# Splitting the GLA decay-level score matmuls in `heads` from three paired stages into six single-level stages

A Trainium2 kernel in raw Bass, reviewed for correctness before it was run.

## The reference

~~~python
import jax, jax.numpy as jnp
from jax import lax
import numpy as np
D_MODEL = 1024
BATCH = 1
SEQ = 1024
DEPTH = 1
CHUNK = 64
Q_BLOCK = 128
HEAD_DIM = 64
SB_WIDTH = 3 * D_MODEL // 8
SB_HEADS = SB_WIDTH // HEAD_DIM
RW_WIDTH = 3 * D_MODEL // 8
RW_HEADS = RW_WIDTH // HEAD_DIM
RW_DECAY_RANK = 32
RW_A_RANK = 32
RW_GATE_RANK = 64
RW_GN_EPS = 64e-5
RW_SPLIT = (RW_WIDTH, RW_WIDTH, RW_WIDTH, RW_DECAY_RANK, RW_A_RANK, RW_GATE_RANK)
RW_IN_WIDTH = sum(RW_SPLIT)
GLA_VAL_WIDTH = D_MODEL // 4
GLA_KEY_WIDTH = GLA_VAL_WIDTH // 2
GLA_DV = 64
GLA_HEADS = GLA_VAL_WIDTH // GLA_DV
GLA_DK = GLA_KEY_WIDTH // GLA_HEADS
GLA_GATE_RANK = 16
GLA_GATE_NORMALIZER = 16.0
GLA_SPLIT = (GLA_KEY_WIDTH, GLA_KEY_WIDTH, GLA_VAL_WIDTH, GLA_GATE_RANK, GLA_VAL_WIDTH)
GLA_IN_WIDTH = sum(GLA_SPLIT)
MIX_WIDTH = SB_WIDTH + RW_WIDTH + GLA_VAL_WIDTH
IN_WIDTH = 3 * SB_WIDTH + RW_IN_WIDTH + GLA_IN_WIDTH
D_FF = 4 * D_MODEL
EPS = 1e-6
kernel_name = 'hybrid_sb_rwkv7_gla_block'
def split_sizes(t, sizes):
    idx = [int(i) for i in np.cumsum(sizes)[:-1]]
    return jnp.split(t, idx, axis=-1)
def rmsnorm(x, gain):
    xf = x.astype(jnp.float32)
    y = xf * lax.rsqrt(jnp.mean(xf * xf, axis=-1, keepdims=True) + EPS)
    return (y * gain.astype(jnp.float32)).astype(x.dtype)
def head_rmsnorm(o, gain, n_heads):
    B, T, C = o.shape
    oh = o.reshape(B, T, n_heads, C // n_heads)
    return rmsnorm(oh, gain.reshape(n_heads, C // n_heads)).reshape(B, T, C)
def token_shift(p, mu):
    prev = jnp.pad(p, ((0, 0), (1, 0), (0, 0)))[:, :-1]
    return p + (prev - p) * mu
def stick_breaking_attention(q, k, v):
    B, T, C = q.shape
    H = SB_HEADS
    Dh = C // H
    n_blk = T // Q_BLOCK
    qh = q.reshape(B, n_blk, Q_BLOCK, H, Dh).transpose(1, 0, 2, 3, 4)
    kh = k.reshape(B, T, H, Dh)
    vh = v.reshape(B, T, H, Dh)
    key_pos = jnp.arange(T)
    scale = Dh ** -0.5
    def block(args):
        q_blk, blk = args
        z = jnp.einsum('bqhd,bkhd->bhqk', q_blk, kh).astype(jnp.float32) * scale
        q_pos = blk * Q_BLOCK + jnp.arange(Q_BLOCK)
        mask = key_pos[None, :] < q_pos[:, None]
        log_1m_beta = jnp.where(mask, jax.nn.log_sigmoid(-z), 0.0)
        between = lax.cumsum(log_1m_beta, axis=3, reverse=True) - log_1m_beta
        weights = jnp.where(mask, jnp.exp(jax.nn.log_sigmoid(z) + between), 0.0)
        return jnp.einsum('bhqk,bkhd->bqhd', weights.astype(vh.dtype), vh)
    out = lax.map(block, (qh, jnp.arange(n_blk)))
    return out.transpose(1, 0, 2, 3, 4).reshape(B, T, C)
def rwkv7_time_mix(rw_in, mu, w0, w_up, a0, a_up, g_up, k_k, k_a, r_k, gn_g, gn_b):
    B, T, _ = rw_in.shape
    H, N = RW_HEADS, HEAD_DIM
    f32 = jnp.float32
    r, k, v, wd, ad, gd = split_sizes(token_shift(rw_in, mu), RW_SPLIT)
    log_w = -jax.nn.softplus(-(w0 + jnp.tanh(wd) @ w_up).astype(f32)) - 0.5
    decay = jnp.exp(-jnp.exp(log_w))
    a = jax.nn.sigmoid((a0 + ad @ a_up).astype(f32))
    g = jax.nn.sigmoid(gd) @ g_up
    def heads(t):
        return t.astype(f32).reshape(B, T, H, N)
    kk = heads(k * k_k)
    kk = kk * lax.rsqrt(jnp.maximum(jnp.sum(kk * kk, axis=-1, keepdims=True), 1e-12))
    k_mod = k.astype(f32) * (1.0 + (a - 1.0) * k_a)
    rh, kh, vh, wh, ah = heads(r), heads(k_mod), heads(v), heads(decay), heads(a)
    a_vec = -kk
    b_vec = kk * ah
    def step(S, inp):
        r_t, w_t, k_t, v_t, a_t, b_t = inp
        sa = jnp.einsum('bhvk,bhk->bhv', S, a_t)
        S = S * w_t[:, :, None, :] + sa[..., None] * b_t[:, :, None, :] + v_t[..., None] * k_t[:, :, None, :]
        return S, jnp.einsum('bhvk,bhk->bhv', S, r_t)
    xs = tuple(t.transpose(1, 0, 2, 3) for t in (rh, wh, kh, vh, a_vec, b_vec))
    S0 = jnp.zeros((B, H, N, N), f32)
    _, y = lax.scan(step, S0, xs)
    y = y.transpose(1, 0, 2, 3)
    mean = jnp.mean(y, axis=-1, keepdims=True)
    var = jnp.mean(jnp.square(y - mean), axis=-1, keepdims=True)
    yn = (y - mean) * lax.rsqrt(var + RW_GN_EPS) * gn_g.astype(f32).reshape(H, N) + gn_b.astype(f32).reshape(H, N)
    bonus = jnp.sum(rh * kh * r_k.astype(f32).reshape(H, N), axis=-1, keepdims=True) * vh
    out = (yn + bonus).reshape(B, T, H * N) * g.astype(f32)
    return out.astype(rw_in.dtype)
def gla_linear_attention(q, k, v, gd, g, gate_up, gate_b, norm_g):
    B, T, _ = q.shape
    H, DK, DV, C = GLA_HEADS, GLA_DK, GLA_DV, CHUNK
    nc = T // C
    f32 = jnp.float32
    log_alpha = jax.nn.log_sigmoid((gd @ gate_up + gate_b).astype(f32)) / GLA_GATE_NORMALIZER
    def chunks(t, d):
        return t.astype(f32).reshape(B, nc, C, H, d).transpose(1, 0, 3, 2, 4)
    qc = chunks(q, DK) * (DK ** -0.5)
    kc, vc, lc = chunks(k, DK), chunks(v, DV), chunks(log_alpha, DK)
    causal = jnp.tril(jnp.ones((C, C), dtype=bool))
    def step(S, inp):
        q_c, k_c, v_c, la_c = inp
        b = jnp.cumsum(la_c, axis=2)
        o_inter = jnp.einsum('bhtk,bhkv->bhtv', q_c * jnp.exp(b), S)
        diff = b[:, :, :, None, :] - b[:, :, None, :, :]
        decay = jnp.exp(jnp.where(causal[:, :, None], diff, -jnp.inf))
        scores = jnp.einsum('bhtk,bhsk,bhtsk->bhts', q_c, k_c, decay)
        o_intra = jnp.einsum('bhts,bhsv->bhtv', scores, v_c)
        b_last = b[:, :, -1:, :]
        S = S * jnp.exp(b_last)[:, :, 0, :, None] + jnp.einsum('bhsk,bhsv->bhkv', k_c * jnp.exp(b_last - b), v_c)
        return S, o_inter + o_intra
    S0 = jnp.zeros((B, H, DK, DV), f32)
    _, o = lax.scan(step, S0, (qc, kc, vc, lc))
    o = o.transpose(1, 0, 3, 2, 4).reshape(B, T, H * DV)
    o = head_rmsnorm(o, norm_g, H) * jax.nn.silu(g.astype(f32))
    return o.astype(q.dtype)
def setup_inputs(seed: int = 0) -> dict:
    key = jax.random.key(seed)
    ks = jax.random.split(key, 26)
    f32 = jnp.float32
    L = DEPTH
    def nrm(k, shape, scale):
        return jax.random.normal(k, shape, f32) * scale
    def gain(k, shape):
        return 1.0 + 0.05 * jax.random.normal(k, shape, f32)
    return {
        'x': nrm(ks[0], (BATCH, SEQ, D_MODEL), 1.0),
        'pre_mix_g': gain(ks[1], (L, D_MODEL)),
        'w_in': nrm(ks[2], (L, D_MODEL, IN_WIDTH), D_MODEL ** -0.5),
        'sb_norm_g': gain(ks[3], (L, SB_WIDTH)),
        'rw_mu': jax.random.uniform(ks[4], (L, RW_IN_WIDTH), f32, 0.2, 0.8),
        'rw_w0': jax.random.uniform(ks[5], (L, RW_WIDTH), f32, -5.0, 1.0),
        'rw_w_up': nrm(ks[6], (L, RW_DECAY_RANK, RW_WIDTH), 0.5 * RW_DECAY_RANK ** -0.5),
        'rw_a0': nrm(ks[7], (L, RW_WIDTH), 0.1),
        'rw_a_up': nrm(ks[8], (L, RW_A_RANK, RW_WIDTH), 0.5 * RW_A_RANK ** -0.5),
        'rw_g_up': nrm(ks[9], (L, RW_GATE_RANK, RW_WIDTH), RW_GATE_RANK ** -0.5),
        'rw_k_k': 0.85 + 0.05 * jax.random.normal(ks[10], (L, RW_WIDTH), f32),
        'rw_k_a': gain(ks[11], (L, RW_WIDTH)),
        'rw_r_k': nrm(ks[12], (L, RW_WIDTH), 0.1),
        'rw_gn_g': gain(ks[13], (L, RW_WIDTH)),
        'rw_gn_b': nrm(ks[14], (L, RW_WIDTH), 0.01),
        'gla_gate_up': nrm(ks[15], (L, GLA_GATE_RANK, GLA_KEY_WIDTH), GLA_GATE_RANK ** -0.5),
        'gla_gate_b': nrm(ks[16], (L, GLA_KEY_WIDTH), 0.5),
        'gla_norm_g': gain(ks[17], (L, GLA_VAL_WIDTH)),
        'w_out': nrm(ks[18], (L, MIX_WIDTH, D_MODEL), MIX_WIDTH ** -0.5),
        'post_mix_g': gain(ks[19], (L, D_MODEL)),
        'pre_ffn_g': gain(ks[20], (L, D_MODEL)),
        'w_ff1': nrm(ks[21], (L, D_MODEL, D_FF), D_MODEL ** -0.5),
        'w_ff2': nrm(ks[22], (L, D_FF, D_MODEL), D_FF ** -0.5),
        'post_ffn_g': gain(ks[23], (L, D_MODEL)),
    }
def reference(x, pre_mix_g, w_in, sb_norm_g, rw_mu, rw_w0, rw_w_up, rw_a0, rw_a_up, rw_g_up,
              rw_k_k, rw_k_a, rw_r_k, rw_gn_g, rw_gn_b, gla_gate_up, gla_gate_b, gla_norm_g,
              w_out, post_mix_g, pre_ffn_g, w_ff1, w_ff2, post_ffn_g):
    for l in range(DEPTH):
        h = rmsnorm(x, pre_mix_g[l])
        proj = h @ w_in[l]
        sb_in, rw_in, gla_in = split_sizes(proj, (3 * SB_WIDTH, RW_IN_WIDTH, GLA_IN_WIDTH))
        sb_q, sb_k, sb_v = split_sizes(sb_in, (SB_WIDTH, SB_WIDTH, SB_WIDTH))
        o_sb = head_rmsnorm(stick_breaking_attention(sb_q, sb_k, sb_v), sb_norm_g[l], SB_HEADS)
        o_rw = rwkv7_time_mix(rw_in, rw_mu[l], rw_w0[l], rw_w_up[l], rw_a0[l], rw_a_up[l], rw_g_up[l],
                              rw_k_k[l], rw_k_a[l], rw_r_k[l], rw_gn_g[l], rw_gn_b[l])
        g_q, g_k, g_v, g_gd, g_g = split_sizes(gla_in, GLA_SPLIT)
        o_gla = gla_linear_attention(g_q, g_k, g_v, g_gd, g_g, gla_gate_up[l], gla_gate_b[l], gla_norm_g[l])
        mixed = jnp.concatenate([o_sb, o_rw, o_gla], axis=-1) @ w_out[l]
        x = x + rmsnorm(mixed, post_mix_g[l])
        h = rmsnorm(x, pre_ffn_g[l])
        ff = jnp.square(jax.nn.relu(h @ w_ff1[l])) @ w_ff2[l]
        x = x + rmsnorm(ff, post_ffn_g[l])
    return x
_drawn_inputs = setup_inputs
def setup_inputs(seed=0):
    import zlib
    import numpy as np
    out = dict(_drawn_inputs(seed))
    spreads = {}
    factors = {'rw_w_up': 5.736,
     'rw_a0': 3.247,
     'rw_k_k': 4.828,
     'rw_k_a': 3.16,
     'rw_gn_g': 3.516,
     'rw_gn_b': 8.0,
     'gla_norm_g': 4.149}
    for name, (base, spread) in spreads.items():
        noise = np.random.default_rng([zlib.crc32(name.encode()), seed]).standard_normal(out[name].shape)
        drawn = base * np.exp(spread * noise) if base else spread * noise
        out[name] = __import__('jax').numpy.asarray(drawn.astype(out[name].dtype))
    for name, factor in factors.items():
        out[name] = (out[name] * factor).astype(out[name].dtype)
    return out
~~~

## The kernel before

This version passed the check below.

Parts that the change does not touch are left out, as marked.

~~~python
from contextlib import ExitStack
import concourse.bass as bass
from concourse import mybir
ALU = mybir.AluOpType
ACT = mybir.ActivationFunctionType
AX = mybir.AxisListType
F32 = mybir.dt.float32
F32R = mybir.dt.float32r
U32 = mybir.dt.uint32
P = 128
D = 1024
T = 1024
KB = D // P
TB = T // P
HALF = 512
NH = T // HALF
SBW = 384
RWW = 384
PAIRS = 3
IN_W = 3216
MIX = 1024
DFF = 4096
EPS = 1e-6
EXP_LN = "natural_log_exp_and_others"
GN_EPS = 64e-5
C = 64
SB_Q, SB_K, SB_V = 0, 384, 768
RW_R, RW_K, RW_V, RW_LOW = 1152, 1536, 1920, 2304
GLA_Q, GLA_K, GLA_V, GLA_GD, GLA_G = 2432, 2560, 2688, 2944, 2960
PARAMS = (("pre_mix_g", 8), ("sb_norm_g", 3), ("rw_w0", 3), ("rw_a0", 3), ("rw_k_k", 3), ("rw_k_a", 3),
          ("rw_r_k", 3), ("rw_gn_g", 3), ("rw_gn_b", 3), ("rw_mu", 10), ("gla_gate_b", 1), ("gla_norm_g", 2))
RW_COLS = ("w0", "a0", "k_k", "k_a", "r_k", "gn_g", "gn_b", "mu_r", "mu_k", "mu_v")
# ... lines 33 to 38 left out
COL, NCOL = param_columns()
class Region:
# ... lines 41 to 44 left out
    def sb(self, name, shape, dt=F32):
        return self.stack.enter_context(self.nc.sbuf_tensor(f"{self.tag}_{name}", shape, dt))
    def bank(self, name, cols=HALF):
        return self.stack.enter_context(self.nc.psum_tensor(f"{self.tag}_ps_{name}", [P, cols], F32))
    def sem(self, name):
        got = self.semaphores.enter_context(self.nc.semaphore(f"{self.tag}_{name}"))
# ... lines 51 to 66 left out
SB_MASKS = ("same64", "never", "later", "later_only")
FAR = 1e30
KEYS, KCOLS = P - 1, TB * P + 16
USED = TB * P + 2 + T - TB * KEYS
class Early:
    AT = 104 * 256
# ... lines 73 to 92 left out
def front(nc, con, args, proj, mixed, levels_d, early_pair, left):
    ident, col = con["ident"], con["col"]
    NG, NU, W, JC = 2, 6, 256, 4
    UN = T // W
    WID = PAIRS * W
    HW = WID // 2
    NC = PAIRS * JC
    NB = NG * NU
    DECAY = 0.6065306597126334
    B16, B8 = 16, 8
    PACKED = ("up16", "up64", "upd64", "low32", "low64", "same16")
    LAST = UN - 1
    RW_BLOCKS = ([(RW_LOW, 9)] + [(RW_K + p * P, 3 + p) for p in range(PAIRS)]
                 + [(RW_R + p * P, p) for p in range(PAIRS)] + [(RW_V + p * P, 6 + p) for p in range(PAIRS)])
    OTHER = [(n * P, P) for n in range(RW_R // P)] + [(GLA_Q + n * P, P) for n in range(6)] + [(GLA_Q + 6 * P, 16)]
    NRW, NO = len(RW_BLOCKS), len(OTHER)
    HALF_BLOCKS = NRW + NO
    BLOCKS = []
# ... lines 111 to 113 left out
    NBL = len(BLOCKS)
    XH = HALF // P
    FIRST_TURN = NRW + 4
    FILL = {"p1": (6,), "p2": (6,), "p3": (16,), "p4": (21,), "p5": (3,), "p6": (3,),
# ... lines 118 to 123 left out
    PREP = ("p1", "p2", "p3", "p4", "p5", "p6")
# ... lines 125 to 137 left out
    with ExitStack() as st:
# ... lines 139 to 151 left out
        AT, BT, KT, RT = [(even[n], odd[n]) for n in ("at", "bt", "kt", "rt")]
# ... lines 153 to 159 left out
        NS = JC + 1
# ... lines 161 to 170 left out
        diag_d = nc.dram_tensor("rw_diagonal_blocks", [P, NB, B16], F32, kind="Internal").ap()
        back_d = nc.dram_tensor("rw_inverted_blocks", [P, NB, B16], F32, kind="Internal").ap()
        QT, MT, KW = [slots[n][:].rearrange("p h u c -> p (h u) c") for n in ("s0", "lo32", "lo64")]
# ... lines 174 to 184 left out
        F = [r.bank(f"F{n}") for n in range(2)]
        K = [r.bank(f"K{n}") for n in range(4)]
        S = [r.bank(f"S{n}") for n in range(2)]
# ... lines 188 to 206 left out
        def pair(ap, p):
            return ap[:, p * W:(p + 1) * W]
        def side(p):
            return S[p // 2][:, (p % 2) * W:(p % 2) * W + W]
        def blocks6(ap):
            return ap[:, 0:HW].rearrange("p (u c) -> p u c", c=C)
        ORDER = ("xd", "ak", "rb", "rk", "ld", "wv", "z32", "rt16", "r32", "rt32", "z64", "r64")
# ... lines 214 to 217 left out
        TURN = {"a": K[0:2], "b": S, "k": K[0:2], "v": S}
        Y1, Y2 = K[0:2], K[2:4]
        CH = [slice(C * n, C * n + C) for n in range(2)]
        def chunk(n):
            return slice(C * n, C * n + C)
        def turn_bank(g):
# ... lines 224 to 228 left out
        MADE = 5 + 6 + 12
        CONSTS = 12 + 7 + len(PACKED) + 1 + len(SB_MASKS) + 3 + PAIRS
# ... lines 231 to 248 left out
        SB_BLOCKS = RW_R // P
# ... lines 250 to 261 left out
        def _(sp):
# ... lines 263 to 284 left out
            def trip(i):
                sp.wait_ge(s("diag"), i * NG + NG)
                sp.dma_start(diag_d, diag[:]).then_inc(s("diag_out"), 16)
                sp.wait_ge(s("diag_out"), i * 16 + 16)
                for n in range(P // B16):
# ... lines 290 to 392 left out
        def _(act):
# ... lines 394 to 469 left out
            def early(k):
                for n, dst, bias in (("w", sw, "w0"), ("a", sa, "a0")):
# ... lines 472 to 474 left out
                    for p in range(PAIRS):
                        act.activation(pair(dst, p), side(p), ACT.Sigmoid, bias=param(bias, p)).then_inc(s("sig_" + n), 1)
                    if k:
                        serve(k - 1, "e" if n == "w" else "f")
# ... lines 479 to 651 left out
        def _(dve):
# ... lines 653 to 793 left out
            def invert(i):
# ... lines 795 to 806 left out
                R, N = corners(inverse[:]), corners(mine[:])
# ... lines 808 to 863 left out
            def diagonal_sums(k):
                own = kk[:].rearrange("p (h u c) -> p h u c", h=NG, u=NU)
                for h in range(NG):
                    dve.wait_ge(s("t_xd"), k * NG + h + 1)
                    dve.tensor_reduce(diag[:, NU * h:NU * h + NU, :], own[:, h].rearrange("p j (n c) -> p j c n", c=B16),
                                      AX.X, ALU.add).then_inc(s("diag"), 1)
            def core(i):
                nxt = i < LAST
# ... lines 872 to 884 left out
                def add_to_r(name, before):
                    for h in range(NG):
                        grp("m_" + name, h)
                        grp("t_" + before, h)
                        R = slots["R"][:, h]
# ... lines 890 to 1037 left out
        def _(pe):
# ... lines 1039 to 1115 left out
            def bonuses(k):
# ... lines 1117 to 1121 left out
                for p in range(PAIRS):
                    m = pe.matmul(side(p), same_r[:, p, :], pair(sa, p), start=True, stop=True)
                m.then_inc(s("bonus_mm"), 1)
            def turn(n, k):
# ... lines 1126 to 1129 left out
                if n == "b":
                    pe.wait_ge(s("bonus_made"), k + 1)
                if n in "kv":
                    pe.wait_ge(s("nat_a" if n == "k" else "nat_b"), k * 2 + 2)
                for h in range(2):
# ... lines 1135 to 1138 left out
            def norm(i):
# ... lines 1140 to 1148 left out
                m.then_inc(s("back"), 1)
            def gate(i):
                pe.wait_ge(s("affine"), (i + 1) * PAIRS)
                for p in range(PAIRS):
                    m = pe.matmul(side(p), ups[64:128, p * P:(p + 1) * P], low[64:128, i * W:(i + 1) * W],
                                  start=True, stop=True)
                m.then_inc(s("gate_mm"), 1)
            def products(name, left, right):
                for u in range(NU):
                    for h in range(NG):
                        for c in range(2):
                            ts = chunk(2 * u + c)
                            m = pe.matmul(bank_of(name, h)[CH[c], chunk(u)], left[CH[h], ts], right[CH[h], ts],
                                          start=True, stop=True)
                        if u == NU - 1:
                            m.then_inc(s("m_" + name), 1)
            def core(i):
# ... lines 1166 to 1175 left out
                def square(name, left, right, needs):
                    n = ORDER.index(name)
                    for h in range(NG):
# ... lines 1179 to 1181 left out
                        for u in range(NU):
                            for c in range(2):
                                m = pe.matmul(bank_of(name, h)[CH[c], chunk(u)], left(h, u)[CH[c]], right(h, u)[CH[c]],
                                              start=True, stop=True)
                        m.then_inc(s("m_" + name), 1)
                def crossed(name, left, right, needs, there):
# ... lines 1188 to 1192 left out
                    for u in range(NU):
                        for c in range(2):
                            for h in range(NG):
                                at, to = (c, c ^ h) if there else (c ^ h, c)
                                m = pe.matmul(bank_of(name, h)[CH[to], chunk(u)], left(h, u)[CH[at]],
                                              ident[CH[at], CH[at]] if right is None else right(h, u)[CH[at]],
                                              start=True, stop=True)
# ... lines 1200 to 1242 left out
                if i:
                    gate(i - 1)
                crossed("rt32", slot("R"), None, ("r32",), True)
                crossed("z64", slot("lo64"), slot("R"), ("r32",), True)
# ... lines 1247 to 1291 left out
                for u in range(NU):
                    for c in range(2):
                        for h in range(NG):
                            m = pe.matmul(S[c][CH[h], chunk(u)], gu[CH[c], h, u, 0:C], slots["rb"][CH[c], h, u, :],
                                          start=True, stop=True)
                m.then_inc(s("m_qt"), 1)
# ... lines 1298 to 1301 left out
                for h in range(NG):
                    for u in range(NU):
                        for c in range(2):
                            pe.matmul(Y1[h][CH[c], chunk(u)], slots["rb"][CH[c], h, u, :], gu[CH[c], h, u, C:P],
                                      start=True, stop=False)
                        for c in range(2):
                            m = pe.matmul(Y1[h][CH[c], chunk(u)], slots["rk"][CH[c], h, u, :], nat["v"][CH[c], u, CH[h]],
                                          start=False, stop=True)
                    m.then_inc(s("m_y1"), 1)
                fill(i, "n")
            def scan_step(i, j):
# ... lines 1313 to 1320 left out
                for p in range(PAIRS):
                    for h in range(2):
                        m = pe.matmul(S[j % 2][CH[h], chunk(p)], MT[CH[h], p * JC + j, :], state[CH[h], p, slot_at(q), :],
                                      start=False, stop=True, skip_group_check=True)
                m.then_inc(s("step_mm"), 1)
            def outputs(i, j):
                q = i * JC + j
                t, c = j // 2, j % 2
                for p in range(PAIRS):
                    for h in range(2):
                        m = pe.matmul(Y2[h][CH[c], chunk(2 * p + t)], QT[CH[h], p * JC + j, :],
                                      state[CH[h], p, slot_at(q), :], start=True, stop=True)
                return m
# ... lines 1334 to 1370 left out
            norm(LAST)
            gate(LAST)
            fill(LAST, "t3")
def broadcast_rows(ap, n=P):
    return ap.to_broadcast((n, ap.shape[1]))
class Ahead:
# ... lines 1377 to 1390 left out
    def load(self, sp, some):
        B = len(self.raw)
# ... lines 1393 to 1397 left out
    def split_high(self, pool, n):
        _, width, h, _ = self.pieces[n]
        B = len(self.raw)
# ... lines 1401 to 1429 left out
def back(nc, con, ahead, x, post_mix_g, pre_g, x1, ops_d, hH, hL, gH, gL, raw2, plain, rounded, banks, w1, w2, post_g, out):
    ident = con["ident"]
    NP, QB = DFF // (2 * P), KB // 2
    P1, P2, P3, P4, P5, P6, P7 = range(7)
    SLOTS = 9
    def f32(ap):
        return ap.bitcast(F32)
    with ExitStack() as st:
# ... lines 1438 to 1449 left out
        BANK = {(0, 0): 0, (1, 0): 1, (2, 0): 2, (3, 0): 3, (0, 1): 4, (1, 1): 5, (2, 1): 0, (3, 1): 4, (4, 0): 1,
                (4, 1): 5, (5, 0): 2, (5, 1): 0, (6, 0): 3, (6, 1): 4, (7, 0): 1, (7, 1): 5}
        FREED = {(2, 1): 1, (3, 1): 1, (4, 0): 2, (4, 1): 2, (5, 0): 3, (5, 1): 3, (6, 0): 4, (6, 1): 4,
# ... lines 1453 to 1461 left out
        LO, HI = slice(0, HALF), slice(HALF, T)
        first, second = slice(0, QB), slice(QB, KB)
        rawT = {1: turnedT[:, first, :], 4: turnedT[:, second, :],
                3: plain.hH[:, first, HI], 2: plain.hL[:, first, HI]}
        TH = {1: gH[:, :, LO], 2: gL[:, :, LO], 3: oH[:, first, :], 4: oL[:, first, :]}
        TL = {1: gH[:, :, HI], 2: gL[:, :, HI], 3: oH[:, second, :], 4: oL[:, second, :]}
        MOVING = {P1: (hH[:, first, LO], hL[:, first, LO]), P2: (hH[:, second, LO], hL[:, second, LO]),
                  P3: (hH[:, second, HI], hL[:, second, HI]), P4: (TH[4], TL[4]), P5: (TH[1], TL[1]),
                  P6: (TH[2], TL[2]), P7: (TH[3], TL[3])}
        SEQ = [(0, P1), (1, P1), (0, P2), (1, P2), (2, P1), (2, P2)]
# ... lines 1472 to 1475 left out
        NQ, AT = len(SEQ), {x: q for q, x in enumerate(SEQ)}
        EARLY = 6
        def slot_of(q):
            return q if q < EARLY else (q - EARLY) % SLOTS
        def in_slots(a):
            flat = a.hT[:].rearrange("p k t -> p (k t)").rearrange("p (s n) -> p s n", n=D)
            return ([a.slot03[:, n, :] for n in range(4)] + [a.slot45[:, n, :] for n in range(2)]
                    + [flat[:, n, :] for n in range(4)])
        slots, operands = in_slots(plain)[0:SLOTS], in_slots(rounded)[0:SLOTS]
        us = in_slots(plain)[SLOTS]
        u2, u3 = us[:, 0:HALF], us[:, HALF:D]
        def operand(q):
# ... lines 1488 to 1498 left out
        OPERANDS = ("a11", "a22", "a11+a22", "-a11-a12", "a12-a22", "-a21-a22", "a21-a11")
# ... lines 1500 to 1506 left out
        SUM_AT = {"a11+a22": 1, "-a11-a12": 2, "a12-a22": 3, "-a21-a22": 4, "a21-a11": 5}
        def operand_rows(k, name):
            return ops_d[OPERANDS.index(name)][k * P:(k + 1) * P, :]
        BANKS = [(0, 3, 4, 6), (2, 1, 5, 7)]
# ... lines 1511 to 1514 left out
        NK = NP
        bankA, bankB = [banks[n] for n in (0, 3, 4, 6)], [banks[n] for n in (2, 1, 7, 5)]
        R = [(a[:, 0, :].rearrange("p (n c) -> p n c", n=2), a[:, 1, :].rearrange("p (n c) -> p n c", n=2))
             for a in (rounded.w1A, rounded.xt, rounded.y)]
        R += [(hH[:, 0:2, HI], hH[:, 2:4, HI])]
        KEPT = 12
# ... lines 1521 to 1529 left out
        BLOCKS = [(s, k) for s in range(3) for k in range(NK)] + [(3, k) for k in range(KEPT, NK)]
        ORDER = {x: n for n, x in enumerate(BLOCKS)}
        UNITS, UNIT_AT = [], {}
# ... lines 1533 to 1538 left out
        NU = len(UNITS)
        def unit_slot(u):
            return (NQ - EARLY + u) % SLOTS
        IN_COUNT, seen = {}, [0] * SLOTS
        for u in range(NU + TB):
            n = 16 * sum(1 for name in UNITS[u][2] if name) if u < NU else 16
# ... lines 1545 to 1556 left out
        NPR = {0: 2, 1: 2, 2: 2, 3: 1}
        SUMS = {0: [("b12", "b22", ALU.subtract)], 1: [("b11", "b22", ALU.add), ("b21", "b22", ALU.add)],
# ... lines 1559 to 1585 left out
        op_out = {name: r.sem(f"op_out{n}") for n, name in enumerate(OPERANDS)}
        u_in = [r.sem(f"u_in{n}") for n in range(SLOTS)]
        f_sum, f_high, f_low = r.sem("f_sum"), r.sem("f_high"), r.sem("f_low")
        k_high, k_low = r.sem("k_high"), r.sem("k_low")
# ... lines 1590 to 1605 left out
        T_ORDER = [(1, 45), (2, 45), (3, 45), (4, 45)] + [(n, j) for j in (6, 7) for n in (2, 1, 3, 4)]
        T_DONE = {2: 9, 1: 10, 3: 11, 4: 12}
# ... lines 1608 to 1619 left out
        FIRST_F = {NQ - 6: 0, NQ - 4: 1, NQ - 2: 2}
        @block.sync
        def _(sp):
# ... lines 1623 to 1666 left out
            def load_unit(u):
                s, k, names = UNITS[u]
                if u < SLOTS:
                    sp.wait_ge(made, NQ - SLOTS + u + 1)
                else:
                    sp.wait_ge(*split_done(*UNITS[u - SLOTS][0:2]))
                for n, name in enumerate(names):
                    if name is None:
# ... lines 1675 to 1704 left out
            for j in range(TB):
                u = NU + j
                sp.wait_ge(*split_done(*UNITS[u - SLOTS][0:2]))
                sp.dma_start(slots[unit_slot(u)], x1_d[j]).then_inc(u_in[unit_slot(u)], 16)
            for j in range(4):
# ... lines 1710 to 1717 left out
        def _(act):
            def split(q):
# ... lines 1720 to 1728 left out
                elif EARLY <= q < 2 * EARLY:
                    act.wait_ge(made, q - EARLY + 1)
                elif 2 * EARLY <= q < EARLY + SLOTS:
                    act.wait_ge(t_low, len(T_ORDER))
                elif q >= EARLY + SLOTS:
                    act.wait_ge(made, q - SLOTS + 1)
                act.copy(operand(q)[0], source(q)).then_inc(high, 1)
            for n in range(KB):
# ... lines 1737 to 1754 left out
            def take_high(j):
                for n in range(2):
                    act.wait_ge(turned, 2 * j + n + 1)
                    got = tbank[n][:].rearrange("p (k t) -> p k t", k=QB)
                    ks, ts = (second if n else first), slice(j * P, (j + 1) * P)
                    if j < 4 or n:
                        act.copy(hH[:, ks, ts], got).then_inc(hhigh, 1)
# ... lines 1762 to 1853 left out
            RECTIFY = {P7: (0, 3, c22_sum), P4: (1, 2, c21_sum), P3: (2, 1, c12_sum)}
# ... lines 1855 to 1919 left out
        def _(dve):
            SUMS_BEFORE = [(p, P6) for p in range(3)] + [(p, P1) for p in range(3, NP)]
# ... lines 1922 to 1970 left out
            def take_low(j):
                for n in range(0 if j < 4 else 1, 2):
                    dve.wait_ge(hraw, 2 * j + n + 1)
                    ks, ts = (second if n else first), slice(j * P, (j + 1) * P)
                    dve.tensor_tensor(hL[:, ks, ts], tbank[n][:].rearrange("p (k t) -> p k t", k=QB),
                                      f32(hH[:, ks, ts]), ALU.subtract).then_inc(hlow, 1)
# ... lines 1977 to 2310 left out
class Linear:
    def __init__(self, nc, stack):
# ... lines 2313 to 2322 left out
        r.sb("own0", [P, own])
        self.gate = [sb(f"gate{h}", [P, 2, HALF]) for h in range(NH)]
        self.v = [[sb(f"v{h}{n}", [P, HALF]) for n in range(2)] for h in range(NH)]
        self.gd, self.gate_up = sb("gd", [16, T]), sb("gate_up", [16, P])
# ... lines 2327 to 2337 left out
def heads(nc, con, args, proj, mixed, levels_d, early, ahead, banks, g, left):
    ident, col = con["ident"], con["col"]
    mask = {name: con["sb_masks"][:, n, :] for n, name in enumerate(SB_MASKS)}
    DH = 64
    QC = T // HALF
    CAP = 41.5
    UNITS = []
# ... lines 2345 to 2349 left out
    NU = len(UNITS)
    NV = NU // 2
    NZ, AHEAD = 4, 3
    END = [sum(1 for x in UNITS if x[1] <= c) for c in range(QC)]
    NTH = [sum(1 for x in UNITS[0:n] if not x[5]) for n in range(NU + 1)]
    NG = NTH[NU]
    TURNS = (range(1, 5), (0, 5, 6, 7), (8,))
    VALUES_READY = [1 + max([n for n in range(3) if any(x[2] in TURNS[n] for x in UNITS[0:u + 1])]) for u in range(NU)]
    with ExitStack() as st:
# ... lines 2359 to 2362 left out
        E = [r.sb(f"E{n}", [P, HALF]) for n in range(4)]
        SP = E
        row = [r.sb(f"row{n}", [1, HALF]) for n in range(4)]
        W = [r.sb(f"W{n}", [P, HALF]) for n in range(4)]
        eps = r.sb("eps", [P, 1])
        O, osq = [r.sb(f"O{n}", [P, T]) for n in range(2)], r.sb("osq", [P, T])
        outT = r.sb("outT", [P, T])
        Z, OB, X, G = banks[0:NZ], banks[NZ], banks[NZ + 1], banks[NZ + 2:NZ + 4]
        sems = {}
        def s(name):
            if name not in sems:
                sems[name] = r.sem(name)
            return sems[name]
        LAST = PAIRS - 1
        SQUARE_AT, SUM_AT, ROOT_AT = (None, 13, 8), (None, (14, 16), (9, 11)), (None, (15, 17), (10, 12))
        SCALE_AT, HIGH_AT, LOW_AT = (None, 21, 16), (None, 22, 17), (None, 25, 20)
        SPLIT_AT = 14
        K_PARTS = ((slice(4 * P, USED), 20, 23), (slice(2 * P, 4 * P), 24, 27), (slice(0, 2 * P), NU, NU + 2))
        Q_PARTS = ((slice(0, HALF), 14, 17), (slice(HALF, T), NU + 4, NU + 7))
        NK, NQ = 2 * len(K_PARTS), 2 * len(Q_PARTS)
        TAKE_AT, TURN_AT = END[0] + AHEAD, (3, 5)
        VALUES = [sum(1 for x in UNITS if x[0] == 0 and x[1] <= c) for c in range(QC)]
        GH, DK, DV, CH, NL, LAG = 4, 32, 64, HALF // C, 6, 26
        MIXED = SBW + RWW
        SLOTS = {"gate": 0, "turn_v": 3, "diag": 6, "turn_k": 9, "kv": 11, "level0": 13, "level1": 16, "level2": 19,
                 "out": 22, "sums": 25,
                 "arg": 1, "exp_x": 2, "log_x": 3, "vnat0": 4, "vnat1": 5, "qin_exp": 6, "kout_exp": 7, "factor0": 8,
                 "factor1": 9, "knat": 10, "factor2": 11, "kv_out": 12, "factor3": 13, "abs_g": 14, "exp_g": 15,
                 "factor4": 16, "factor5": 17, "log_g": 18, "o0": 23, "o1": 23, "square": 24, "lo0": 25, "lo1": 26,
                 "rs": 27,
                 "soft": 4, "scan": 5, "to_last": 6, "diff0": 6, "diff1": 7, "diag0": 7, "diag1": 8, "qin": 8, "kout": 8,
                 "keys0": 9, "keys1": 10, "diff2": 10, "diff3": 11, "keys2": 12, "state": 13, "keys3": 14,
                 "take0": 14, "take1": 15, "diff4": 15, "diff5": 16, "take2": 17, "keys4": 17, "take3": 18, "keys5": 18,
                 "soft_g": 19, "take4": 20, "take5": 21, "both0": 26, "both1": 27, "result0": 28, "result1": 28}
        def issue(pieces):
            ahead_ = [next(pieces)]
            def advance(unit):
                while ahead_[0] is not None and h_slot(ahead_[0]) <= unit:
                    ahead_[0] = next(pieces, None)
            return advance
        def h_slot(piece):
            h, label = piece
            return h * LAG + SLOTS[label]
        def chunk(c):
            return slice(c * C, c * C + C)
        def group(hd):
            return slice(DK * hd, DK * hd + DK)
        def side(n):
            return slice(C * n, C * n + C)
        def second(ap, m):
            return ap.rearrange("p (b two m) -> p b two m", two=2, m=m)[:, :, 1, :]
        def first_(ap, m):
            return ap.rearrange("p (b two m) -> p b two m", two=2, m=m)[:, :, 0, :]
        def gla_loads(sp):
            sp.dma_start(g.gate_up[:], args["gla_gate_up"].rearrange("l p n -> (l p) n")).then_inc(s("in_gd0"), 16)
            for h in range(NH):
# ... lines 2419 to 2427 left out
                for n in range(2):
                    sp.dma_start(g.gate[h][:, n, :], proj[GLA_G + n * P:GLA_G + (n + 1) * P, hs]
                                 ).then_inc(s(f"in_gg{h}"), 16)
                if h == 0:
                    for n in range(2):
                        sp.dma_start(g.levels[side(n), :, :], levels_d[side(n), :, side(n)]).then_inc(s("in_levels"), 16)
        def gla_stores(sp, h):
            for n in range(2):
# ... lines 2436 to 2444 left out
        def gla_scalar(act):
            def pieces():
                bias = col[:, COL["gla_gate_b"]:COL["gla_gate_b"] + 1]
                for h in range(NH):
                    def factor(n):
                        act.wait_ge(s("g_diff"), h * NL + n + 1)
                        d = g.D[n % 4]
                        act.activation(d[:], d[:], ACT.Exp, scale=1.0 / 16).then_inc(s("g_factor"), 1)
# ... lines 2453 to 2499 left out
                    if h:
                        act.wait_ge(s("g_both"), 2 * h)
                    act.activation(g.lg[:], g.gate[h][:], ACT.Abs).then_inc(s("g_abs"), 1)
                    yield h, "exp_g"
                    act.wait_ge(s("g_abs"), h + 1)
# ... lines 2505 to 2526 left out
                        act.activation(g.osq[:, n, :], G[n][:], ACT.Ln, scale=1.0 / DV, bias=eps[:]).then_inc(s("g_lo"), 1)
                    yield h, "rs"
                    act.wait_ge(s("g_both"), 2 * h + 2)
                    act.activation(g.osq[:], g.osq[:], ACT.Exp, scale=-0.5).then_inc(s("g_rs"), 1)
            return issue(pieces())
        def gla_vector(dve):
            eye = g.eye[:]
            c3 = lambda ap: ap.rearrange("p (c t) -> p c t", t=C)
            def pieces():
                dve.tensor_tensor(eye, ident[:, 0:C], ident[:, C:P], ALU.add).then_inc(s("g_eye"), 1)
                for h in range(NH):
                    w = lambda name, n=None: dve.wait_ge(s(name), h + 1 if n is None else n)
                    def keys(n):
                        m = 1 << n
                        d = g.D[n % 4][:]
                        w("g_factor", h * NL + n + 1)
                        dve.tensor_tensor(first_(d, m), first_(d, m), first_(g.k[h][:], m), ALU.mult)
                        dve.tensor_tensor(second(d, m), second(d, m), second(g.q[h][:], m), ALU.mult
                                          ).then_inc(s("g_keys"), 1)
                    def take(n):
                        m = 1 << n
                        msk = second(g.levels[:, n, :].bitcast(U32), m).unsqueeze(1).to_broadcast([P, CH, C // (2 * m), m])
                        w("in_levels", 32)
                        for r_ in range(2):
                            w("g_level_mm", h * 3 + n // 2 + 1)
                            if n:
                                w("g_taken", 2 * (h * NL + n - 1) + r_ + 1)
                            else:
                                w("g_diagonal", 2 * h + r_ + 1)
                            dst = second(g.A[:, r_].rearrange("p c t -> p (c t)"), m)
                            src = G[r_][:, (n % 2) * (HALF // 2):(n % 2 + 1) * (HALF // 2)]
                            dve.copy_predicated(dst.rearrange("p (c b) m -> p c b m", c=CH), msk,
                                                src.rearrange("p (c b m) -> p c b m", c=CH, m=m)).then_inc(s("g_taken"), 1)
                    yield h, "soft"
                    w("g_log")
                    dve.scalar_tensor_tensor(g.x[:], g.x[:], 0.0, g.e[:], ALU.min, ALU.subtract).then_inc(s("g_soft"), 1)
                    yield h, "scan"
                    w("g_soft")
                    if h:
                        w("from_start", h)
                        w("g_decay", h)
                    else:
                        w("g_zeroed", 1)
                    dve.tensor_tensor_scan(g.cum[:], g.starts[:], g.x[:], 0.0, ALU.mult, ALU.add).then_inc(s("g_cum"), 1)
                    yield h, "to_last"
                    w("g_cum")
                    if h:
                        w("g_knat_mm", h)
                    dve.tensor_tensor(c3(g.kout[:]), c3(g.cum[:])[:, :, C - 1:C].to_broadcast([P, CH, C]), c3(g.cum[:]),
                                      ALU.subtract).then_inc(s("to_last"), 1)
                    for r_ in range(2):
                        yield h, f"diag{r_}"
                        w("g_diag_mm", 2 * h + r_ + 1)
                        if h:
# ... lines 2581 to 2624 left out
                    w("g_logg")
                    dve.scalar_tensor_tensor(g.lg[:], g.gate[h][:], 0.0, g.lg[:], ALU.min, ALU.subtract
                                             ).then_inc(s("g_softg"), 1)
                    yield h, "take4"
# ... lines 2629 to 2637 left out
                    for n in range(2):
# ... lines 2639 to 2643 left out
                        w("g_gained", 2 * h + n + 1)
                        dve.tensor_tensor(g.O[:, n, :], g.O[:, n, :], g.gate[h][:, n, :], ALU.mult
                                          ).then_inc(s("g_mixed"), 1)
            return issue(pieces())
        def gla_pool(pool):
            def pieces():
                for h in range(NH):
                    w = lambda name, n=None: pool.wait_ge(s(name), h + 1 if n is None else n)
                    def differences(n):
                        m = 1 << n
                        w("g_cum")
                        pairs_done = (h * NL + n - 4) // 2 + 1
                        if h or n >= 4:
                            w("g_level_mm", pairs_done)
                        cu, d = g.cum[:], g.D[n % 4][:]
                        nb = HALF // (2 * m)
                        mid = first_(cu, m)[:, :, m - 1:m].to_broadcast([P, nb, m])
                        pool.tensor_tensor(first_(d, m), mid, first_(cu, m), ALU.subtract)
                        pool.tensor_tensor(second(d, m), second(cu, m), mid, ALU.subtract).then_inc(s("g_diff"), 1)
                    yield h, "diff0"
                    differences(0)
# ... lines 2665 to 2675 left out
        def gla_tensor(pe):
            def pieces():
                for h in range(NH):
                    w = lambda name, n=None: pe.wait_ge(s(name), h + 1 if n is None else n)
                    yield h, "gate"
                    w(f"in_gd{h}", 16 if h else 32)
                    if h:
                        w("g_lo", 2 * h)
                    pe.matmul(G[0][:], g.gate_up[:], g.gd[:, half(h)], start=True, stop=True).then_inc(s("gate_mm"), 1)
                    yield h, "turn_v"
                    w(f"in_gv{h}", 32)
                    w("g_arg")
                    for c in range(CH):
                        for n in range(2):
                            for r_ in range(2):
                                m = pe.matmul(G[r_][side(n), chunk(c)], g.v[h][n][side(r_), chunk(c)],
                                              ident[side(r_), side(r_)], start=True, stop=True)
                                if c == CH - 1 and n:
                                    m.then_inc(s("g_vnat_mm"), 1)
                    yield h, "diag"
                    w(f"in_gq{h}", 16)
                    w(f"in_gk{h}", 16)
                    w("g_vnat", 2 * h + 2)
                    for c in range(CH):
                        for hd in range(GH):
                            m = pe.matmul(G[hd % 2][side(hd // 2), chunk(c)], g.k[h][group(hd), chunk(c)],
                                          g.q[h][group(hd), chunk(c)], start=True, stop=True)
                            if c == CH - 1 and hd >= 2:
                                m.then_inc(s("g_diag_mm"), 1)
                    yield h, "turn_k"
                    w("g_kout")
                    w("g_diagonal", 2 * h + 2)
                    for c in range(CH):
                        for n in range(2):
                            m = pe.matmul(G[0][side(n), chunk(c)], g.kout[side(n), chunk(c)], ident[side(n), side(n)],
                                          start=True, stop=True)
                    m.then_inc(s("g_knat_mm"), 1)
                    yield h, "kv"
                    w("g_knat")
                    for c in range(CH):
                        for hd in range(GH):
                            n, r_ = hd // 2, hd % 2
                            m = pe.matmul(G[1][group(hd), chunk(c)], g.knat[side(n), c, DK * r_:DK * r_ + DK],
                                          g.vnat[side(n), r_, c, :], start=True, stop=True)
                    m.then_inc(s("g_kv_mm"), 1)
                    for two in range(3):
                        yield h, f"level{two}"
                        w("g_keys", h * NL + 2 * two + 2)
                        if two:
                            w("g_taken", 2 * (h * NL + 2 * two))
                        else:
                            w("g_kv")
                        for lv in range(2):
                            n = 2 * two + lv
                            d = g.D[n % 4]
                            for c in range(CH):
                                for hd in range(GH):
                                    at = lv * (HALF // 2) + c * (C // 2)
                                    mm = 1 << n
                                    m = pe.matmul(G[hd % 2][side(hd // 2), at:at + C // 2]
                                                  .rearrange("p (b m) -> p b m", m=mm),
                                                  d[group(hd), chunk(c)], second(d[group(hd), chunk(c)], mm),
                                                  start=True, stop=True)
                        m.then_inc(s("g_level_mm"), 1)
                    yield h, "out"
                    w("g_taken", 2 * (h + 1) * NL)
                    w("g_state")
                    w("g_qin")
                    for c in range(CH):
                        for n in range(2):
                            for r_ in range(2):
                                pe.matmul(G[n][side(r_), chunk(c)], g.vnat[side(n), r_, c, :], g.A[side(n), r_, c, :],
                                          start=c == 0, stop=True, skip_group_check=True)
                    for c in range(CH):
                        for n in range(2):
                            for r_ in range(2):
                                hd = 2 * n + r_
                                m = pe.matmul(G[n][side(r_), chunk(c)], g.S[group(hd), :, c], g.qin[group(hd), chunk(c)],
                                              start=False, stop=True, skip_group_check=True)
                            if c == CH - 1:
                                m.then_inc(s("g_o_mm"), 1)
                    yield h, "sums"
                    w("g_osq")
                    w("g_o", 2 * h + 2)
                    for n in range(2):
                        pe.matmul(G[n][:], mask["same64"], g.osq[:, n, :], start=True, stop=True).then_inc(s("g_sum"), 1)
            return issue(pieces())
# ... lines 2763 to 3086 left out
def hybrid_block(nc, args, out):
    proj = nc.dram_tensor("projected", [IN_W, T], F32, kind="Internal").ap()
    mixed = nc.dram_tensor("mixed", [MIX, T], F32, kind="Internal").ap()
    x1 = nc.dram_tensor("x_after_mixers", [T, D], F32, kind="Internal").ap()
    levels_d = nc.dram_tensor("level_masks", [P, 6, P], F32, kind="Internal").ap()
    ops_d = nc.dram_tensor("second_operands", [7, DFF // 2, HALF], F32, kind="Internal").ap()
# ... lines 3093 to 3115 left out
_INS = ["x", "pre_mix_g", "w_in", "sb_norm_g", "rw_mu", "rw_w0", "rw_w_up", "rw_a0", "rw_a_up", "rw_g_up",
        "rw_k_k", "rw_k_a", "rw_r_k", "rw_gn_g", "rw_gn_b", "gla_gate_up", "gla_gate_b", "gla_norm_g",
        "w_out", "post_mix_g", "pre_ffn_g", "w_ff1", "w_ff2", "post_ffn_g"]
def kernel(**inputs):
# ... lines 3120 to 3124 left out
    for name in _INS:
        a = np.ascontiguousarray(inputs[name])
        arrays[f"in_{name}"] = a
        args[name] = nc.dram_tensor(f"in_{name}", a.shape, mybir.dt.from_np(a.dtype), kind="ExternalInput").ap()
    out = nc.dram_tensor("out_x", [1, T, D], F32, kind="ExternalOutput").ap()
# ... lines 3130 to 3133 left out
~~~

## The change

The within-chunk GLA scores come from six decay levels, which TensorE used to compute two at a time before VectorE merged them into `g.A`. The change gives each level its own stage, slot and `g_level_mm` increment, so a level can start once its own keys are ready. A level waits only for the merge two levels back, which last used its half of the `G` banks. TensorE's work spreads more evenly over the attention units, and each even `take` can begin one level sooner.

~~~diff
--- before.py
+++ after.py
@@ -2383,9 +2383,10 @@
         TAKE_AT, TURN_AT = END[0] + AHEAD, (3, 5)
         VALUES = [sum(1 for x in UNITS if x[0] == 0 and x[1] <= c) for c in range(QC)]
         GH, DK, DV, CH, NL, LAG = 4, 32, 64, HALF // C, 6, 26
         MIXED = SBW + RWW
-        SLOTS = {"gate": 0, "turn_v": 3, "diag": 6, "turn_k": 9, "kv": 11, "level0": 13, "level1": 16, "level2": 19,
+        SLOTS = {"gate": 0, "turn_v": 3, "diag": 6, "turn_k": 9, "kv": 11, "level0": 13, "level1": 14, "level2": 16,
+                 "level3": 17, "level4": 19, "level5": 20,
                  "out": 22, "sums": 25,
                  "arg": 1, "exp_x": 2, "log_x": 3, "vnat0": 4, "vnat1": 5, "qin_exp": 6, "kout_exp": 7, "factor0": 8,
                  "factor1": 9, "knat": 10, "factor2": 11, "kv_out": 12, "factor3": 13, "abs_g": 14, "exp_g": 15,
                  "factor4": 16, "factor5": 17, "log_g": 18, "o0": 23, "o1": 23, "square": 24, "lo0": 25, "lo1": 26,
@@ -2547,9 +2548,9 @@
                         m = 1 << n
                         msk = second(g.levels[:, n, :].bitcast(U32), m).unsqueeze(1).to_broadcast([P, CH, C // (2 * m), m])
                         w("in_levels", 32)
                         for r_ in range(2):
-                            w("g_level_mm", h * 3 + n // 2 + 1)
+                            w("g_level_mm", h * NL + n + 1)
                             if n:
                                 w("g_taken", 2 * (h * NL + n - 1) + r_ + 1)
                             else:
                                 w("g_diagonal", 2 * h + r_ + 1)
@@ -2717,26 +2718,23 @@
                             n, r_ = hd // 2, hd % 2
                             m = pe.matmul(G[1][group(hd), chunk(c)], g.knat[side(n), c, DK * r_:DK * r_ + DK],
                                           g.vnat[side(n), r_, c, :], start=True, stop=True)
                     m.then_inc(s("g_kv_mm"), 1)
-                    for two in range(3):
-                        yield h, f"level{two}"
-                        w("g_keys", h * NL + 2 * two + 2)
-                        if two:
-                            w("g_taken", 2 * (h * NL + 2 * two))
+                    for n in range(NL):
+                        yield h, f"level{n}"
+                        w("g_keys", h * NL + n + 1)
+                        if n >= 2:
+                            w("g_taken", 2 * (h * NL + n - 1))
                         else:
                             w("g_kv")
-                        for lv in range(2):
-                            n = 2 * two + lv
-                            d = g.D[n % 4]
-                            for c in range(CH):
-                                for hd in range(GH):
-                                    at = lv * (HALF // 2) + c * (C // 2)
-                                    mm = 1 << n
-                                    m = pe.matmul(G[hd % 2][side(hd // 2), at:at + C // 2]
-                                                  .rearrange("p (b m) -> p b m", m=mm),
-                                                  d[group(hd), chunk(c)], second(d[group(hd), chunk(c)], mm),
-                                                  start=True, stop=True)
+                        d, mm = g.D[n % 4], 1 << n
+                        for c in range(CH):
+                            for hd in range(GH):
+                                at = (n % 2) * (HALF // 2) + c * (C // 2)
+                                m = pe.matmul(G[hd % 2][side(hd // 2), at:at + C // 2]
+                                              .rearrange("p (b m) -> p b m", m=mm),
+                                              d[group(hd), chunk(c)], second(d[group(hd), chunk(c)], mm),
+                                              start=True, stop=True)
                         m.then_inc(s("g_level_mm"), 1)
                     yield h, "out"
                     w("g_taken", 2 * (h + 1) * NL)
                     w("g_state")
~~~

## The check

The check is the build for the chip, then a run in the instruction-level simulator with its race detector on. The run must end, and the outputs must be finite and agree with the reference within bounds. The ways it can end:

A. it passes
B. a data race: two accesses to the same memory (SBUF, PSUM or DRAM) that nothing orders, a PSUM bank conflict among them
C. a semaphore race: a wait that different increments can meet, or an increment or clear that is not ordered with a wait and can change what the wait sees
D. deadlock or hang: instructions wait on each other for ever, whether the build finds the cycle, the simulator stops, or the run times out
E. NaN or inf turns up in an output or on the way
F. wrong values: finite, but they differ from the reference by more than the check allows
G. a read of memory that was never written or still holds another tile's data, or an access out of bounds
H. the build refuses the kernel: no space, an operand or instruction that the hardware rules do not allow, or a check of the builder such as low-precision accumulation
I. the chip stops the program with an error

## The review, before the run

**Semaphore recount.** `m.then_inc(s("g_level_mm"), 1)` ran three times per half `h` and now runs six times. Two engines wait on this semaphore.
- VectorE's `take(n)` is updated: `w("g_level_mm", h * NL + n + 1)` is exactly "level n of half h has finished".
- GpSimd's `differences(n)` is not updated. It still computes `pairs_done = (h * NL + n - 4) // 2 + 1`, which counts pairs.

**`g.D[n % 4]` reuse.** For n of 4 and 5, `differences(n)` overwrites the buffer that level n-4 read, so the correct wait is now `h * NL + n - 3`.
- h=0, n=4: waits for 1, needs 1. Safe.
- h=0, n=5: waits for 1, needs 2. By this wait alone, GpSimd may write `D[1]` while level 1 still reads it as stationary and moving operand.
- h=1, n=0..3: waits for 2, 2, 3, 3. These are too small, but `w("g_cum")` covers them. The second scan follows `take(5)` of the first half in VectorE order, and that take waited for 6.
- h=1, n=4 and 5: both wait for 4, need 7 and 8. The first half already left the count at 6, so the wait holds nothing back. By this wait alone, the Exp in place, the `keys` products and the level matmul on `D[0]` and `D[1]` are all unguarded against the new write.

Slots 15 and 16 put these differences after levels 0 and 1 in the unit schedule. That only places instructions in each engine's stream and is not a cross-engine wait. Ordering through the attention units' own semaphores is possible in the omitted code, but nothing shown supplies it.

**PSUM banks `G[0]`, `G[1]`.** Each is a whole 512-column fp32 bank. Level n writes columns `(n % 2) * (HALF // 2)` onward on all four quadrants of both banks. The address reuse is right: `w("g_taken", 2 * (h * NL + n - 1))` means takes through n-2 are done.

The bank is not protected. Level 1 waits only for `g_keys` and `g_kv`. `take(0)` may start as soon as level 0 increments to 1, and it reads columns 0..255 of `G[r_]` while level 1 writes columns 256..511 of the same bank and quadrants. The same holds for level 3 against `take(2)` (wait 4, so takes 0 and 1 only) and level 5 against `take(4)`. Levels 2 and 4 likewise do not wait for takes 1 and 3.

The Trainium skill's PSUM page says two engines on one bank and quadrant collide even at disjoint columns. The old code avoided this at both ends: a take waited for both levels of its pair, and the next pair waited for all earlier takes. The new slots even put `level1` and `take0` at 14, `level3` and `take2` at 17, and `level5` and `take4` at 20.

**Closed points.**
- Keys: `h * NL + n + 1` matches one `g_keys` increment per level.
- Entry to level 0: `g_kv` follows the evacuation of `G[1]`, and the `kv` stage waited for `g_knat`, which frees `G[0]`.
- Exit: `out` waits for `2 * (h + 1) * NL` takes, so all level results are read first.
- Deadlock: level n needs take n-2 and keys n; take n needs level n and take n-1; the smaller GpSimd wait cannot block more. No cycle is visible.
- Slot order is monotone for TensorE: 13, 14, 16, 17, 19, 20, 22.
- Shapes, columns and operands per level equal the old `lv` loop with `n = 2 * two + lv`. `start=True` clears written-bits, not data, and no accumulation is open.
- Numerics are unchanged when the order holds.

The least trustworthy place is the overlap of level n+1 with `take(n)` in one bank, followed closely by the stale `pairs_done`. The first is a pair of unordered accesses.

Chances: A 5%, B 89%, C 1%, D 2%, E 0.5%, F 1.5%, G 0.5%, H 0.3%, I 0.2%.

Forecast: B

## The result

The version failed with a data race.

~~~text
PsumBankConflict: PSUM bank conflict (core 0): DVE READ(all_ps_b6) and the earlier PE WRITE(all_ps_b6) both use PSUM bank 6, partitions 0-31, and nothing orders them: the earlier instruction is PE instruction #3812 and engine DVE is only synchronized with PE instructions through #3801. Two engines may not access one 2048-byte PSUM bank within the same 32-partition quadrant at the same time, reads included and whether or not their bytes overlap (here partitions 0-63 on PE and 0-127 on DVE): the bank is one single-ported RAM per partition and the hardware does not arbitrate. On trn2 the NEFF runs to completion and NRT reports TRAINIUM_NC_ERROR_TYPE_PSUM_COLLISION (NRT_EXEC_COMPLETED_WITH_ERR, code 1004), a colliding read can return corrupted data and a colliding Activation or DVE write is mostly dropped; measured for every pairing of a PE write, an Activation read or write and a DVE read or write in one block, clean across quadrants and across banks. Order the two with a semaphore wait, or put them on different banks. (neuron-cc's scheduler fences such pairs, in a pass concourse does not run; Tile serializes the accesses to each PSUM bank.)
Prior Instruction I-8818 :  PE Matmult out=[dt.float32@all_ps_b6_set+288:[[512, 64], [1, 32]]] in=[dt.float32@gla_D1_set+66:[[512, 32], [4, 16], [1, 2]], dt.float32@gla_D1_set+64:[[512, 32], [1, 64]]] start_tensor_calc=True stop_tensor_calc=True tile_size=(32, 64) tile_position=(0, 0) 
Current Instruction I-8047 : DVE CopyPredicated wait:S[sb_g_diagonal]>=1 out=[dt.float32@gla_A_set+1:[[1024, 128], [2, 256]]] in=[dt.uint32@gla_levels_set+1:[[384, 128], [0, 8], [2, 32]], dt.float32@all_ps_b6_set:[[512, 128], [1, 256]]]  update:S[sb_g_taken]++1
~~~

## The repair

A later version passed the same check. Against the failing version:

~~~diff
--- before.py
+++ after.py
@@ -2543,19 +2543,19 @@
                         w("g_factor", h * NL + n + 1)
                         dve.tensor_tensor(first_(d, m), first_(d, m), first_(g.k[h][:], m), ALU.mult)
                         dve.tensor_tensor(second(d, m), second(d, m), second(g.q[h][:], m), ALU.mult
                                           ).then_inc(s("g_keys"), 1)
                     def take(n):
                         m = 1 << n
                         msk = second(g.levels[:, n, :].bitcast(U32), m).unsqueeze(1).to_broadcast([P, CH, C // (2 * m), m])
                         w("in_levels", 32)
                         for r_ in range(2):
-                            w("g_level_mm", h * NL + n + 1)
+                            w("g_level_mm", h * 3 + n // 2 + 1)
                             if n:
                                 w("g_taken", 2 * (h * NL + n - 1) + r_ + 1)
                             else:
                                 w("g_diagonal", 2 * h + r_ + 1)
                             dst = second(g.A[:, r_].rearrange("p c t -> p (c t)"), m)
                             src = G[r_][:, (n % 2) * (HALF // 2):(n % 2 + 1) * (HALF // 2)]
                             dve.copy_predicated(dst.rearrange("p (c b) m -> p c b m", c=CH), msk,
                                                 src.rearrange("p (c b m) -> p c b m", c=CH, m=m)).then_inc(s("g_taken"), 1)
                     yield h, "soft"
@@ -2716,31 +2716,32 @@
                     for c in range(CH):
                         for hd in range(GH):
                             n, r_ = hd // 2, hd % 2
                             m = pe.matmul(G[1][group(hd), chunk(c)], g.knat[side(n), c, DK * r_:DK * r_ + DK],
                                           g.vnat[side(n), r_, c, :], start=True, stop=True)
                     m.then_inc(s("g_kv_mm"), 1)
                     for n in range(NL):
                         yield h, f"level{n}"
                         w("g_keys", h * NL + n + 1)
-                        if n >= 2:
-                            w("g_taken", 2 * (h * NL + n - 1))
-                        else:
+                        if n == 0:
                             w("g_kv")
+                        elif n % 2 == 0:
+                            w("g_taken", 2 * (h * NL + n))
                         d, mm = g.D[n % 4], 1 << n
                         for c in range(CH):
                             for hd in range(GH):
                                 at = (n % 2) * (HALF // 2) + c * (C // 2)
                                 m = pe.matmul(G[hd % 2][side(hd // 2), at:at + C // 2]
                                               .rearrange("p (b m) -> p b m", m=mm),
                                               d[group(hd), chunk(c)], second(d[group(hd), chunk(c)], mm),
                                               start=True, stop=True)
-                        m.then_inc(s("g_level_mm"), 1)
+                        if n % 2:
+                            m.then_inc(s("g_level_mm"), 1)
                     yield h, "out"
                     w("g_taken", 2 * (h + 1) * NL)
                     w("g_state")
                     w("g_qin")
                     for c in range(CH):
                         for n in range(2):
                             for r_ in range(2):
                                 pe.matmul(G[n][side(r_), chunk(c)], g.vnat[side(n), r_, c, :], g.A[side(n), r_, c, :],
                                           start=c == 0, stop=True, skip_group_check=True)
~~~

## Which parts matter

Each of these was run through the same check:

- only the part of the repair at lines 2552 to 2552 (from `w("g_level_mm", h * NL + n + 1)`) of the failing version: failed with a data race, as before
- only the part of the repair at lines 2725 to 2729 (from `if n >= 2:`) of the failing version: failed with a data race, as before
- only the part of the repair at lines 2737 to 2737 (from `m.then_inc(s("g_level_mm"), 1)`) of the failing version: deadlocked ("DeadlockException: Deadlock detected! / simulate(): machine quiescent with 6 timeline(s) still parked — deadlock: /   core 0 I-6636: parked on SemWait { wait: SyncWait { sync_type: semaphore, id: 232, ant_name: Some("sb_k"), wait_mode: sem_ge_imm, wait_value: Some(6), wait_reg: None }, receive_overhead_ns: 0 }")
- the repair without its part at lines 2552 to 2552 (from `w("g_level_mm", h * NL + n + 1)`) of the failing version: deadlocked ("DeadlockException: Deadlock detected! / simulate(): machine quiescent with 41 timeline(s) still parked — deadlock: /   core 0 I-6636: parked on SemWait { wait: SyncWait { sync_type: semaphore, id: 232, ant_name: Some("sb_k"), wait_mode: sem_ge_imm, wait_value: Some(6), wait_reg: None }, receive_overhead_ns: 0 }")
- the repair without its part at lines 2725 to 2729 (from `if n >= 2:`) of the failing version: failed with a data race ("PsumBankConflict: PSUM bank conflict (core 0): PE WRITE(all_ps_b6) and the earlier DVE READ(all_ps_b6) both use PSUM bank 6, partitions 0-31, and nothing orders them: the earlier instruction is DVE instruction #470 and engine PE is only synchronized with DVE instructions through #469. Two engines may not access one 2048-byte PSUM bank within the same 32-partition quadrant at the same time, reads included and whether or not their bytes overlap (here partitions 0-127 on DVE and 0-63 on PE): the bank is one single-ported RAM per partition and the hardware d")
- the repair without its part at lines 2737 to 2737 (from `m.then_inc(s("g_level_mm"), 1)`) of the failing version: failed with a data race, as before

## Why

The fault is that splitting the pairs removed the ordering on the shared banks `G[0]` and `G[1]`, while each bank still holds an even level in columns 0 to 255 and an odd level in columns 256 to 511.

**Decoding the message**
- `G` is `banks[NZ + 2:NZ + 4]` with `NZ` 4, so bank 6 is `G[0]`.
- The vector instruction reads `all_ps_b6_set` from column 0, 256 columns. It writes `g_A` with step 2 from offset 1, so m is 1. It waits for `sb_g_diagonal` at 1, which is `2 * h + r_ + 1` with h and r_ both 0. It is `take(0)`, first half, first bank.
- The matmul reads `g_D1` from offset 66 in runs of 2 with step 4, so n is 1 and c is 1. Its output column is 288 = 256 + 32. Partitions 0-63 of `G[0]` make hd 0. It is level 1. It belongs to the first half, because that half's `out` waits for all its takes.

**Order of events**
- On PE, level 0 ends with `m.then_inc(s("g_level_mm"), 1)`, giving 1. Level 1 then waits only for `g_keys` at 2 and for `g_kv`.
- On DVE, `take(0)` waits `w("g_level_mm", h * NL + n + 1)`, which is 1.
- So the take and level 1 are both released with no order between them. "only synchronized with PE instructions through #3801" fits the end of level 0. The instruction numbers are not counted out.

The other direction was open too. Level 2 waits for `2 * (h * NL + n - 1)`, which is 2, so `take(1)` may still be reading.

**The repair**
All three parts are needed, and together they cure the fault.
- `if n % 2:` raises the semaphore once per pair, after both levels have written. With only the other two parts, `take(0)` still starts at level 0's increment, and the run failed as before.
- `h * 3 + n // 2 + 1` makes takes count pairs. Without it the run deadlocked. On PE, level 2 waits for `g_taken` at 4, ahead of level 3's increment to 2. On DVE, `take(1)` waits for `g_level_mm` at 2, ahead of the copies that would raise `g_taken` to 4. Each waits for the other.
- `elif n % 2 == 0: w("g_taken", 2 * (h * NL + n))` holds a new pair until all earlier takes are done. Without it the run reported a PE write against an earlier DVE read of bank 6. This fits level 2 against `take(1)`, though the instruction is not counted out.

The increment change alone also deadlocked. Level 3's wait for `g_taken` at 4 stands before its increment to 2, and `take(1)` waits for that 2 before it can raise `g_taken` to 4. In both deadlocks the printed wait on `sb_k` is that of one of the parked timelines, and the code shown does not say which engine it is on.

Dropping `w("g_kv")` for n = 1 is harmless, because level 0 waits for it first. The six slots and the per-level `g_keys` wait stay, so they were not the fault.

**Second hazard**
GpSimd's `pairs_done` still counted pairs while the semaphore counted levels. In the first half, `differences(5)` waited for 1 where level 1's read of `D[1]` needs 2. The repair restores the meaning of that untouched line. No run isolates it, so whether it would have been reported is not settled.

## On a chip

Yes, if the two instructions overlap in time. The Trainium skill's PSUM page states that a TensorE write and a VectorE read in one bank and quadrant raise `PSUM_COLLISION` even at disjoint columns, and that the reader mostly gets wrong data. That page did not measure this predicated copy by name, and no run on a chip is shown.

## The review in hindsight

The review forecast B and named the failing pair. The deciding step was: "`take(0)` may start as soon as level 0 increments to 1, and it reads columns 0..255 of `G[r_]` while level 1 writes columns 256..511 of the same bank and quadrants." The tool reported exactly that take and that level.

What decided it was ordering by bank and quadrant and not by column. By columns alone the new `g_taken` wait looks right, and the review says so before rejecting it.

Its further sentence, "Levels 2 and 4 likewise do not wait for takes 1 and 3", fits the run without the `g_taken` part of the repair, which failed in the opposite direction.

The stale `pairs_done` arithmetic holds for n = 4 and 5 of the failing version, but no run confirms a race on `g.D`. For the second half's n = 2 the review's "too small" is not right: only level 2 of the first half used `D[2]`, so the wait of 3 is enough there. The review opened with that hazard and came to the bank second, although it rated the bank the less trustworthy place.

## What to carry to other kernels

When a stage that fills a PSUM bank is split into smaller stages, check the order per bank and quadrant in both directions: reader after every writer of the bank, and next writer after every reader. Disjoint columns do not separate two engines. When the number of increments of a semaphore changes, recompute every wait on it on every engine in the same edit: two of the partial repairs here mixed pair counts with level counts and deadlocked.
